# A change to a kernel

A Trainium2 kernel in raw Bass. Each change is traced through the code before it is run; then its result is given, and at the end why.

## The inputs

From the reference program:

~~~python
D_MODEL = 2048
BATCH = 1
SEQ = 1024
DEPTH = 1
CHUNK = 64
N_MEM = 256
EPS = 1e-6
ROPE_THETA = 10000.0
A_HEADS = 16
A_KV_HEADS = 2
A_GROUP = A_HEADS // A_KV_HEADS
A_HEAD_DIM = 64
A_WINDOW = 128
A_WIN_CHUNKS = A_WINDOW // CHUNK
A_WIDTH = A_HEADS * A_HEAD_DIM
B_HEADS = 4
B_NOPE = 128
B_ROPE = 64
B_V = 128
B_Q_RANK = 512
B_KV_RANK = 256
B_WIDTH = B_HEADS * B_V
Q_BLOCK = 128
M_HEADS = 4
M_HEAD_DIM = 128
M_WIDTH = M_HEADS * M_HEAD_DIM
MIX_WIDTH = A_WIDTH + B_WIDTH + M_WIDTH
IN_SPLITS = (A_WIDTH, A_KV_HEADS * A_HEAD_DIM, A_KV_HEADS * A_HEAD_DIM, A_WIDTH,
             B_Q_RANK, B_KV_RANK, B_ROPE, B_WIDTH,
             M_WIDTH, M_WIDTH)
IN_WIDTH = sum(IN_SPLITS)
kernel_name = 'hybrid_swa_mla_memxattn_gated_layer'
_drawn_inputs = setup_inputs
def setup_inputs(seed: int = 0) -> dict:
    key = jax.random.key(seed)
    ks = jax.random.split(key, 24)
    def nrm(k, shape, scale):
        return jax.random.normal(k, shape, dtype=jnp.float32) * scale
    def gain(k, shape):
        return 1.0 + 0.02 * jax.random.normal(k, shape, dtype=jnp.float32)
    x = nrm(ks[0], (BATCH, SEQ, D_MODEL), 1.0)
    mem = nrm(ks[1], (BATCH, N_MEM, D_MODEL), 1.0)
    offset = jax.random.randint(ks[2], (BATCH, 1), 0, 16, dtype=jnp.int32) * CHUNK
    positions = (offset + jnp.arange(SEQ, dtype=jnp.int32)[None, :]).astype(jnp.int32)
    return {
        'x': x,
        'mem': mem,
        'positions': positions,
        'g_in': gain(ks[3], (DEPTH, D_MODEL)),
        'w_in': nrm(ks[4], (DEPTH, D_MODEL, IN_WIDTH), D_MODEL ** -0.5),
        'a_g_q': gain(ks[5], (DEPTH, A_HEAD_DIM)),
        'a_g_k': gain(ks[6], (DEPTH, A_HEAD_DIM)),
        'a_sinks': nrm(ks[7], (DEPTH, A_HEADS), 0.5),
        'b_g_cq': gain(ks[8], (DEPTH, B_Q_RANK)),
        'b_w_q_up': nrm(ks[9], (DEPTH, B_Q_RANK, B_HEADS * (B_NOPE + B_ROPE)), B_Q_RANK ** -0.5),
        'b_g_ckv': gain(ks[10], (DEPTH, B_KV_RANK)),
        'b_w_kv_up': nrm(ks[11], (DEPTH, B_KV_RANK, B_HEADS * (B_NOPE + B_V)), B_KV_RANK ** -0.5),
        'b_g_q_nope': gain(ks[12], (DEPTH, B_NOPE)),
        'b_g_q_rope': gain(ks[13], (DEPTH, B_ROPE)),
        'b_g_k_nope': gain(ks[14], (DEPTH, B_NOPE)),
        'b_g_k_rope': gain(ks[15], (DEPTH, B_ROPE)),
        'm_g_mem': gain(ks[16], (DEPTH, D_MODEL)),
        'm_w_kv': nrm(ks[17], (DEPTH, D_MODEL, 2 * M_WIDTH), D_MODEL ** -0.5),
        'm_g_q': gain(ks[18], (DEPTH, M_HEAD_DIM)),
        'm_g_k': gain(ks[19], (DEPTH, M_HEAD_DIM)),
        'w_o': nrm(ks[20], (DEPTH, MIX_WIDTH, D_MODEL), MIX_WIDTH ** -0.5),
    }
def setup_inputs(seed=0):
    import zlib
    import numpy as np
    out = dict(_drawn_inputs(seed))
    spreads = {}
    factors = {'g_in': 8.0,
     'a_g_q': 8.0,
     'a_g_k': 8.0,
     'a_sinks': 8.0,
     'b_g_cq': 8.0,
     'b_g_ckv': 8.0,
     'b_g_q_nope': 8.0,
     'b_g_q_rope': 8.0,
     'b_g_k_nope': 8.0,
     'b_g_k_rope': 8.0,
     'm_g_mem': 8.0,
     'm_g_q': 8.0,
     'm_g_k': 8.0}
    for name, (base, spread) in spreads.items():
        noise = np.random.default_rng([zlib.crc32(name.encode()), seed]).standard_normal(out[name].shape)
        drawn = base * np.exp(spread * noise) if base else spread * noise
        out[name] = __import__('jax').numpy.asarray(drawn.astype(out[name].dtype))
    for name, factor in factors.items():
        out[name] = (out[name] * factor).astype(out[name].dtype)
    return out
~~~

## The kernel

This version passes the check below. Parts that the changes do not touch are left out, as marked.

~~~python
from contextlib import ExitStack
import concourse.bass as bass
import numpy as np
from concourse import mybir
F32 = mybir.dt.float32
F32R = mybir.dt.float32r
I32 = mybir.dt.int32
ALU = mybir.AluOpType
ACT = mybir.ActivationFunctionType
X = mybir.AxisListType.X
P = 128
D = 2048
SEQ = 1024
KT = D // P
TT = SEQ // P
HALF = 512
NMEM = 256
CHUNK = 64
NCHUNK = SEQ // CHUNK
AH, AKV, AD = 16, 2, 64
AJ = AH // AKV
BH, BN, BR, BV = 4, 128, 64, 128
BQR, BKVR = 512, 256
MH, MD = 4, 128
EPS = 1e-6
# ... lines 26 to 31 left out
ROUND = 1.5 * 2.0 ** 23
_C1 = 6.28125
_C2 = float(np.round((TWO_PI - _C1) * 2.0 ** 20) / 2.0 ** 20)
TWO_PI_PARTS = (_C1, _C2, TWO_PI - _C1 - _C2)
G_KV, G_CQ, G_AQ0, G_AQ1, G_MQ, G_GATE0 = 0, 1, 2, 3, 4, 5
# ... lines 37 to 44 stand in the diff
SPLIT = 2
def wait(e, sem, value):
    if isinstance(value, int) and value <= 0:
        return
    e.wait_ge(sem, value)
class Steps:
    def __init__(self, engine, sem):
        self.engine, self.sem, self.n = engine, sem, 0
    def did(self, ins):
        ins.then_inc(self.sem, 1)
        self.n = self.n + 1
    def settle(self):
        self.engine.wait_ge(self.sem, self.n)
def pipelined(engine, n, body, steps=(), tail=2):
    before = [s.n for s in steps]
    body(0)
    per = [s.n - b for s, b in zip(steps, before)]
    with engine.Fori(1, n - tail) as i:
        for s, b, k in zip(steps, before, per):
            s.n = i * k + b
        body(i)
    for last in range(n - tail, n):
# ... lines 67 to 72 stand in the diff
    with ExitStack() as ctx:
        def sem(name):
            return ctx.enter_context(nc.semaphore(name))
        top = [(nc.sbuf_base + 31) // 32 * 32]
        def region(size):
# ... lines 78 to 81 left out
        def at(name, shape, dt, offset):
            return nc.alloc_sbuf_tensor_at(name, shape, dt, offset=offset)
        R0, R1 = region(KT * SEQ * 4), region(KT * SEQ * 4)
        WRAW = region(RAW * 4096)
        WHI, WLO = region(SPLIT * 4096), region(SPLIT * 4096)
        RS, RT = region(16384), region(16384)
        def small(name, shape, dt=F32):
            size = int(np.prod(shape[1:])) * 4
            return at(name, shape, dt, region((size + 31) // 32 * 32))
# ... lines 91 to 96 left out
                return t
            return place
        h_hi = at("h_hi", [P, KT, SEQ], F32R, R0)
        h_lo = at("h_lo", [P, KT, SEQ], F32R, R1)
        x_raw = at("x_raw", [P, KT, SEQ], F32, R1)
# ... lines 102 to 111 stand in the diff
        kr_t = at("kr_t", [P, TT, 1, 32], F32, R0 + 46080)
        mixed = at("mixed", [P, KT, SEQ], F32, R1)
        w_raw = at("w_raw", [P, RAW, 1024], F32, WRAW)
        w_hi = at("w_hi", [P, SPLIT, 1024], F32R, WHI)
        w_lo = at("w_lo", [P, SPLIT, 1024], F32R, WLO)
        S = at("S", [P, 8, HALF], F32, RS)
        T = at("T", [P, 8, HALF], F32, RT)
# ... lines 119 to 123 left out
        ident = small("ident", [P, P])
        cos = small("cos", [P, TT, 32])
        sin = small("sin", [P, TT, 32])
        tab_at = top[0]
# ... lines 128 to 133 left out
        ms_col = small("ms_col", [P, 2])
        cols = small("cols", [P, 2 * KT + 2])
        g_x, g_mem = cols[:, 0:KT], cols[:, KT:2 * KT]
        g_qn, g_kn = cols[:, 2 * KT:2 * KT + 1], cols[:, 2 * KT + 1:2 * KT + 2]
        row_names = (("a_g_q", AD), ("a_g_k", AD), ("b_g_cq", BQR), ("b_g_ckv", BKVR), ("b_g_q_rope", BR),
                     ("b_g_k_rope", BR), ("m_g_q", MD), ("m_g_k", MD), ("invf", 32))
        row_gains = small("row_gains", [P, sum(n for _, n in row_names)])
# ... lines 141 to 146 stand in the diff
        mhalf = small("mhalf", [P, 1])
        kmT = at("kmT", [P, MH, NMEM], F32, rs_row_at)
        vM = at("vM", [P, 2, MH * MD], F32, tab_at)
        ss = small("ss", [P, 64])
        rr = small("rr", [P, 64])
# ... lines 152 to 184 left out
        ps = ctx.enter_context(nc.psum_tensor("ps", [P, 8, HALF], F32))
        def scratch(name, shape):
            return nc.dram_tensor(name, shape, F32, kind="Internal").ap()
# ... lines 188 to 192 left out
        km_s = scratch("km_s", [NMEM, HALF])
        vm_s = scratch("vm_s", [NMEM, HALF])
        row_s = scratch("row_s", [3, SEQ])
        w_loaded = [sem(f"w_loaded{i}") for i in range(RAW)]
        hi_ready, lo_ready, w_used = sem("hi_ready"), sem("lo_ready"), sem("w_used")
        x0_loaded = [sem(f"x0_loaded{i}") for i in range(2)]
        x_loaded = [sem(f"x_loaded{i}") for i in range(KT // 2)]
        h_hi_ready, h_lo_ready = sem("h_hi_ready"), sem("h_lo_ready")
        sq_ready, sq_used, sum_ready = sem("sq_ready"), sem("sq_used"), sem("sum_ready")
        row_stored, col_loaded, col_ready = sem("row_stored"), sem("col_loaded"), sem("col_ready")
        rs_stored, rs_row_loaded = sem("rs_stored"), sem("rs_row_loaded")
        consts_loaded, pool_consts = sem("consts_loaded"), sem("pool_consts")
        angles_ready, trig_ready = sem("angles_ready"), sem("trig_ready")
        acc_done, acc_free, mem_done, mem_free = sem("acc_done"), sem("acc_free"), sem("mem_done"), sem("mem_free")
        t_square, t_ready = sem("t_square"), sem("t_ready")
# ... lines 208 to 216 stand in the diff
        u_loaded = [sem(f"u_loaded{i}") for i in range(2)]
        u_turned, u_chi, u_clo, u_up_q, u_up, u_sq = (
            sem("u_turned"), sem("u_chi"), sem("u_clo"), sem("u_up_q"), sem("u_up"), sem("u_sq"))
        u_q_out, u_kv_out = sem("u_q_out"), sem("u_kv_out")
        u_ms, u_rr, u_done, u_qn, u_kn, u_qr = (
# ... lines 222 to 237 left out
        N_CONSTS = 4
        block = ctx.enter_context(nc.Block())
        NTOK = G_MEM0
        POST_MEM = NTOK
        NPOST = NTOK + 2
# ... lines 243 to 249 stand in the diff
            def load_w(n, slot, first=False):
                if not first:
                    sp.wait_ge(hi_ready, n - (RAW - 1))
                    sp.wait_ge(lo_ready, n - (RAW - 1))
                sp.dma_start(w_raw[:, slot, :], io["w"][n]).then_inc(w_loaded[slot], 16)
            def load_x(k2):
                sp.dma_start(x_raw[:, 2 * k2:2 * k2 + 2, :],
                             io["xT"][2 * k2:2 * k2 + 2].rearrange("k p s -> p k s")).then_inc(x_loaded[k2], 16)
            load_w(0, 0, first=True)
            for k in range(2):
                sp.dma_start(x_raw[:, k, :], io["xT"][k]).then_inc(x0_loaded[k], 16)
# ... lines 261 to 265 left out
            mid = CH_OUT // RAW * RAW
            with sp.Fori(1, mid // RAW) as i:
                for s in range(RAW):
                    load_w(i * RAW + s, s)
            n = mid
# ... lines 271 to 277 stand in the diff
                sp.dma_start(u_in[:, t % 2, 0:BQR], cq_s[t * P:(t + 1) * P, :]).then_inc(u_loaded[t % 2], 16)
                sp.dma_start(u_in[:, t % 2, BQR:], kv_s[t * P:(t + 1) * P, 256:]).then_inc(u_loaded[t % 2], 16)
            sp.wait_ge(w_used, CH_OUT)
            sp.wait_ge(t_stored, 16 * NPOST)
            sp.dma_start(a_kn[:], kv_s[:, 0:P].rearrange("(t p) n -> p t n", p=P)).then_inc(kn_loaded, 16)
            sp.dma_start(c_km[:], km_s.rearrange("(t p) n -> p t n", p=P)).then_inc(km_loaded, 16)
            aq = aq_s.rearrange("s a n -> s (a n)")
            def load_q(c, par):
                wait(sp, A.turned, c - 1)
                sp.dma_start(a_q[:, par, :], aq[bass.ds(c * CHUNK, CHUNK), :]).then_inc(A.q_loaded[par], 16)
            def load_v(c, par):
                wait(sp, A.pv, c - 1)
                row = max(c - 1, 0) if isinstance(c, int) else c - 1
                sp.dma_start(a_v[:, par, :], kv_s[bass.ds(row * CHUNK, P), P:2 * P]).then_inc(a_v_loaded[par], 16)
# ... lines 292 to 299 left out
            sp.wait_ge(u_done, TT)
            sp.dma_start(vM[:], vm_s.rearrange("(t p) n -> p t n", p=P)).then_inc(vm_loaded, 16)
# ... lines 302 to 325 left out
        def _(pool):
            steps = Steps(pool, pool_sem)
# ... lines 328 to 339 left out
            def rms_col(wave, sums, width, col):
                row = sum_row[:, 0:width]
                steps.did(g.partition_all_reduce(row, sums, P, bass.bass_isa.ReduceOp.add))
                steps.settle()
                pool.dma_start(row_s[wave:wave + 1, 0:width], row[0:1, :]).then_inc(row_stored, 16)
                pool.wait_ge(row_stored, 16 * (wave + 1))
                pool.dma_start(col[:], row_s[wave, 0:width].rearrange("(t p) -> p t", p=P),
                               allow_slow_non_contiguous=True).then_inc(col_loaded, 16)
                pool.wait_ge(col_loaded, 16 * (wave + 1))
                steps.did(g.tensor_scalar(col[:], col[:], 1.0 / D, EPS, ALU.mult, ALU.add))
                steps.settle()
                g.tensor_tensor(col[:], col[:], mhalf[:].to_broadcast([P, width // P]), ALU.pow).then_inc(col_ready, 1)
                pool.wait_ge(col_ready, wave + 1)
            roots = [0]
            def root(width):
                pool.wait_ge(ms_ready, roots[0] + 1)
                g.tensor_tensor(rr[:, 0:width], ss[:, 0:width], mhalf[:].to_broadcast([P, width]),
                                ALU.pow).then_inc(rr_ready, 1)
                roots[0] += 1
            pool.wait_ge(sq_used, KT)
# ... lines 360 to 363 left out
            pool.dma_start(rs_row[:], row_s[2:3, :].to_broadcast([P, SEQ])).then_inc(rs_row_loaded, 16)
            rows = lambda a: a.rearrange("(t p) n -> p t n", p=P)
            for post in range(NTOK):
                if post in ROOTS:
                    root(ROOTS[post])
                if post < G_GATE0:
                    dst = {G_KV: kv_s, G_CQ: cq_s, G_AQ0: aq_s[:, 0, :], G_AQ1: aq_s[:, 1, :],
                           G_MQ: mq_s}[post]
                    dst, src = rows(dst), T[:]
                else:
                    j = 4 * (post - G_GATE0)
# ... lines 375 to 390 stand in the diff
                               ).then_inc(uq_loaded, 16)
            root(8)
            for q in range(2):
                pool.wait_ge(w_used, CH_MEM + CPG + 2 + q)
# ... lines 395 to 401 stand in the diff
            pool.wait_ge(u_up, TT)
            pool.wait_ge(u_done, TT)
            for i in range(NCHUNK // 2):
                wait(pool, A.gates_loaded, 16 * i)
                wait(pool, A.gated, 2 * i - 4)
                tok = slice(i * P, (i + 1) * P)
                pool.dma_start(mixed[:, 0:AJ, tok], gate_s[0:AJ, :, tok].rearrange("j p s -> p j s")
                               ).then_inc(A.gates_loaded, 16)
            for h in range(BH):
                wait(pool, B.gates_loaded, 16 * h)
                pool.wait_ge(A.gated, NCHUNK - 2 * (BH - h))
                pool.dma_start(mixed[:, AJ + h, :], gate_s[AJ + h]).then_inc(B.gates_loaded, 16)
            for i in range(TT // 2):
                wait(pool, M.gates_loaded, 16 * i)
                pool.wait_ge(B.gated, TT * (i + 1) - 1)
                tok = slice(2 * i * P, 2 * (i + 1) * P)
# ... lines 418 to 422 left out
            for og in range(OUT_GROUPS + 2):
                if og >= 2:
                    buf = (S, T)[og % 2]
                    parts = 1 if og - 2 < OUT_GROUPS - 1 else 4
                    for part in range(parts):
                        a, b = TT * part // parts, TT * (part + 1) // parts
                        pool.wait_ge(acc_free, TT * (NTOK + og - 2) + b)
# ... lines 430 to 436 left out
        def gate_sigmoid(act, a, group):
            act.wait_ge(acc_free, TT * (group + 1))
            act.wait_ge(t_stored, 16 * group)
            a.activation(T[:], S[:], ACT.Sigmoid).then_inc(t_square, 1)
        @block.scalar
        def _(act):
            a = nc.scalar
            act.dma_start(cols[:], io["cols"]).then_inc(g_loaded, 16)
            def high(n):
                act.wait_ge(w_loaded[n % RAW], 16 * (n // RAW + 1))
                wait(act, w_used, n - SPLIT + 1)
                a.activation(w_hi[:, n % SPLIT, :], w_raw[:, n % RAW, :], ACT.Copy).then_inc(hi_ready, 1)
# ... lines 449 to 452 left out
            act.wait_ge(g_loaded, 16)
            for c in range(CPG):
                high(c)
                for k in X_TILES[c]:
                    act.wait_ge(x_loaded[k // 2] if k >= 2 else x0_loaded[k], 16)
                    a.activation(h_hi[:, k, :], x_raw[:, k, :], ACT.Copy, scale=g_x[:, k:k + 1]).then_inc(h_hi_ready, 1)
# ... lines 459 to 461 left out
                    a.activation(sq, x_raw[:, k, :], ACT.Square).then_inc(sq_ready, 1)
            def evacuate(group):
                if group == 0:
                    act.wait_ge(col_ready, 1)
                wait(act, t_ready, group)
                for t in range(TT):
                    if t < TT - 1:
                        act.wait_ge(acc_done, (TT - 1) * group + t + 1)
                    else:
                        act.wait_ge(w_used, CPG * (group + 1))
                    a.activation(S[:, t, :], ps[:, t, :], ACT.Copy, scale=rs_col[:, t:t + 1]).then_inc(acc_free, 1)
                if group == 0:
                    act.wait_ge(sq_used, KT)
                else:
# ... lines 476 to 509 stand in the diff
            def up_in(t):
                act.wait_ge(u_turned, t + 1)
                wait(act, u_up, t - 1)
                a.activation(c_hi[:, t % 2].rearrange("p k s -> p (k s)"),
                             ps[:, 0:2, :].rearrange("p a n -> p (a n)")[:, 0:768], ACT.Copy).then_inc(u_chi, 1)
# ... lines 515 to 517 left out
            for m in range(2):
                if m == 0:
                    act.wait_ge(col_ready, 2)
                act.wait_ge(t_ready, NTOK + m)
                for t in range(2):
                    act.wait_ge(mem_done, m + 1) if t == 0 else act.wait_ge(w_used, CH_MEM + CPG * (m + 1))
                    a.activation(S[:, t, :], ps[:, MEM_BANKS[m][t], :], ACT.Copy, scale=ms_col[:, t:t + 1]
# ... lines 525 to 532 stand in the diff
                    act.wait_ge(zeroed, 2)
                    for g in range(2):
                        rows = slice(64 * g, 64 * g + 64)
                        a.activation(krT[rows, g, :], ps[rows, 3:5, :].rearrange("p a n -> p (a n)"), ACT.Copy).then_inc(kr_kept, 1)
                    act.wait_ge(uq_loaded, 32)
                    a.activation(uq_hi[:], uq_raw[:], ACT.Copy).then_inc(up_hi, 1)
                    high(n + 6)
                    act.wait_ge(ukv_loaded, 32)
                    a.activation(ukv_hi[:], ukv_raw[:], ACT.Copy).then_inc(up_hi, 1)
                    high(n + 7)
                    up_in(0)
            def up_out(t):
                if t == 0:
                    act.wait_ge(t_ready, NTOK)
                    act.wait_ge(t_stored, 16 * NTOK)
                act.wait_ge(u_up_q, t + 1)
                wait(act, u_done, t - 1)
# ... lines 550 to 552 left out
                a.activation(u_out[:, t % 2, 768:1280], ps[:, 4, :], ACT.Copy).then_inc(u_kv_out, 1)
                a.activation(vB[:, t, :], ps[:, 5, :], ACT.Copy).then_inc(u_kv_out, 1)
            def up_square(t):
                wait(act, u_kn, t - 1)
                act.wait_ge(u_q_out, t + 1)
                act.wait_ge(u_kv_out, 2 * (t + 1))
                a.activation(u_fin[:, t % 2], u_out[:, t % 2], ACT.Square).then_inc(u_sq, 1)
            def up_keep(t):
# ... lines 561 to 565 left out
                a.activation(qnT[:, :, t * P:(t + 1) * P], ps[:, 6, :].rearrange("p (h s) -> p h s", h=BH), ACT.Copy,
                             scale=g_qn).then_inc(u_qn_kept, 1)
# ... lines 568 to 574 left out
            banks = lambda a, b: ps[:, a:b, :].rearrange("p a n -> p (a n)")
# ... lines 576 to 580 left out
            def exponents(at_, c, par):
                act.wait_ge(at_.max, c + 1)
                wait(act, at_.p_turned, c - 1)
                if at_ is A:
                    a.activation(st[:, par, 4, :], st[:, par, 4, :], ACT.Exp, scale=SCALE_A)
                    for e in range(8):
                        ins = a.activation(a_p[:, par, e, :], ps[:, 2 + 2 * par + e // 4, e % 4 * P:(e % 4 + 1) * P],
                                           ACT.Exp, bias=st[:, par, 1, e:e + 1], scale=SCALE_A,
                                           accum_out=st[:, par, 2, e:e + 1])
# ... lines 590 to 668 left out
        def _(dve):
            v = nc.vector
            steps = Steps(dve, dve_sem)
# ... lines 672 to 674 left out
            def low(n):
                dve.wait_ge(hi_ready, n + 1)
                wait(dve, w_used, n - SPLIT + 1)
                v.tensor_tensor(w_lo[:, n % SPLIT, :], w_raw[:, n % RAW, :], w_hi[:, n % SPLIT, :].bitcast(F32),
                                ALU.subtract).then_inc(lo_ready, 1)
# ... lines 680 to 732 left out
            def mean_squares(pieces):
                for view, a, b, width in pieces:
                    steps.did(v.tensor_reduce(ss[:, a:b], view, X, ALU.add))
                steps.settle()
                for i, (view, a, b, width) in enumerate(pieces):
                    ins = v.tensor_scalar(ss[:, a:b], ss[:, a:b], 1.0 / width, EPS, ALU.mult, ALU.add)
                    if i + 1 < len(pieces):
                        steps.did(ins)
                        steps.settle()
                    else:
                        ins.then_inc(ms_ready, 1)
                roots[0] += 1
# ... lines 745 to 748 left out
            def post(group):
                out = []
                if group == G_KV:
                    out.append(angles)
                    heads = lambda a: a[:, :, 0:128].rearrange("p t (h d) -> p t h d", h=AKV)
# ... lines 754 to 771 left out
                elif group in (G_AQ0, G_AQ1):
                    heads = lambda a: a.rearrange("p t (h d) -> p t h d", h=8)
# ... lines 774 to 793 left out
                elif group in (G_CQ, G_MQ):
                    n, width, gain = (TT, BQR, g_cq) if group == G_CQ else (4 * TT, MD, g_mq)
                    flat = lambda a: a.rearrange("p t (h d) -> p (t h) d", d=width)
                    def squares():
                        dve.wait_ge(t_square, group + 1)
# ... lines 799 to 807 left out
                else:
                    out += [wait_a_chunk, wait_a_chunk, lambda: dve.wait_ge(t_square, group + 1)]
                    def finish():
                        return (v.tensor_tensor(T[:], T[:], S[:], ALU.mult))
                out.append(lambda: (finish().then_inc(t_ready, 1), dve.wait_ge(t_ready, group + 1)))
                return out
            def gate_out(group):
# ... lines 815 to 869 stand in the diff
                                       rr[:, 0:8].unsqueeze(2).to_broadcast([P, TT, BR]), ALU.mult))
                if c in (6, 7):
                    for k in range(3 * c - 18, 3 * c - 15):
                        rotary(kr_b[:], kr_d[:, :, 0:1, :], 1, k, kr_t[:])
# ... lines 874 to 877 left out
            for g in range(2):
                rows = slice(64 - 64 * g, 128 - 64 * g)
                v.memset(krT[rows, g, :], 0.0).then_inc(zeroed, 1)
            def up_in(t):
                dve.wait_ge(u_chi, t + 1)
                v.tensor_tensor(c_lo[:, t % 2].rearrange("p k s -> p (k s)"),
                                ps[:, 0:2, :].rearrange("p a n -> p (a n)")[:, 0:768],
                                c_hi[:, t % 2].rearrange("p k s -> p (k s)").bitcast(F32), ALU.subtract
                                ).then_inc(u_clo, 1)
# ... lines 887 to 898 stand in the diff
            dve.wait_ge(up_hi, 1)
            v.tensor_tensor(uq_lo[:], uq_raw[:], uq_hi[:].bitcast(F32), ALU.subtract).then_inc(up_lo, 1)
            low(n + 7)
            up_in(0)
            dve.wait_ge(up_hi, 2)
            v.tensor_tensor(ukv_lo[:], ukv_raw[:], ukv_hi[:].bitcast(F32), ALU.subtract).then_inc(up_lo, 1)
            dve.wait_ge(mem_free, 4)
            dve.wait_ge(t_stored, 16 * (NTOK + 1))
            v.tensor_copy(T[:, 0:2, :], S[:, 0:2, :]).then_inc(t_ready, 1)
            tables(g_qr)
            def up_squares(t):
                rope, nope = u_fin[:, t % 2, 0:256], u_fin[:, t % 2, 256:1280]
                dve.wait_ge(u_sq, t + 1)
                wait(dve, u_rr, t)
# ... lines 913 to 917 left out
                v.tensor_scalar(ss[:, 8:12], ss[:, 8:12], 1.0 / BR, EPS, ALU.mult, ALU.add).then_inc(u_ms, 1)
# ... lines 919 to 1053 left out
            def add_residual(og):
                buf = (S, T)[og % 2]
                dve.wait_ge(res_loaded[og % 2], 16 * (og // 2 + 1))
                for t in range(TT):
                    if t < TT - 1:
                        dve.wait_ge(acc_done, (TT - 1) * (NTOK + og) + t + 1)
                    else:
                        dve.wait_ge(w_used, CH_OUT + CPG * (og + 1))
                    v.tensor_tensor(buf[:, t, :], ps[:, t, :], buf[:, t, :], ALU.add).then_inc(acc_free, 1)
# ... lines 1063 to 1070 left out
            add_residual(OUT_GROUPS - 1)
        @block.tensor
        def _(pe):
            mm = nc.tensor.matmul
            def three(out, a_hi, a_lo, b_hi, b_lo, start, stop):
# ... lines 1076 to 1082 stand in the diff
                    for kk in range(2):
# ... lines 1084 to 1091 stand in the diff
                                ct, half = b // 2, b % 2
                                col = slice(kk * HALF + ct * P, kk * HALF + (ct + 1) * P)
                                tok = slice(half * HALF, (half + 1) * HALF)
                                ins = three(ps[:, b, :], w_hi[:, slot, col], w_lo[:, slot, col],
                                            h_hi[:, k, tok], h_lo[:, k, tok], k == 0, k == KT - 1)
                            else:
# ... lines 1098 to 1123 stand in the diff
                wait(pe, u_clo, t)
                for k in range(6):
                    ins = turn(ps[:, k // 4, k % 4 * P:(k % 4 + 1) * P], u_in[:, t % 2, k * P:(k + 1) * P], ident[:])
                ins.then_inc(u_turned, 1)
            for m in range(2):
                for c in range(CPG):
                    n = CH_MEM + CPG * m + c
                    pe.wait_ge(lo_ready, n + 1)
                    for kk in range(2):
                        k = 2 * c + kk
                        if m == 0:
# ... lines 1135 to 1142 stand in the diff
                            if k == KT - 1 and t == 0:
                                ins.then_inc(mem_done, 1)
                    ins.then_inc(w_used, 1)
# ... lines 1146 to 1158 stand in the diff
                        ins.then_inc(kr_turned, 1)
            def up(t):
                hi, lo = c_hi[:, t % 2], c_lo[:, t % 2]
                pe.wait_ge(u_clo, t + 1)
                if t == 0:
                    pe.wait_ge(kr_kept, 2)
                    pe.wait_ge(up_lo, 2)
                    pe.wait_ge(mem_free, 4)
                wait(pe, u_q_out, t)
                wait(pe, u_qr_kept, t - 2)
# ... lines 1169 to 1172 left out
                wait(pe, u_kv_out, 2 * t)
# ... lines 1174 to 1178 left out
            def up_back(t):
# ... lines 1180 to 1182 left out
                wait(pe, u_qr_kept, t)
                wait(pe, u_q_out, min(t + 3, TT))
# ... lines 1185 to 1207 left out
            def score(at_, c, par):
                bank = 2 + 2 * par
                if at_ is A:
                    keys = slice(max(c - 1, 0) * CHUNK, max(c - 1, 0) * CHUNK + P)
                    for jp in range(AJ // 2):
                        for g in range(AKV):
                            rows = slice(64 * g, 64 * g + 64)
# ... lines 1215 to 1357 left out
def kernel(x, mem, positions, g_in, w_in, a_g_q, a_g_k, a_sinks, b_g_cq, b_w_q_up, b_g_ckv, b_w_kv_up, b_g_q_nope,
# ... lines 1359 to 1362 left out
    tiles = lambda a: a.reshape(-1, P, a.shape[-1])
    x0, mem0 = f(x)[0], f(mem)[0]
    w = f(w_in)[0]
    cuts = np.cumsum([AH * AD, AKV * AD, AKV * AD, AH * AD, BQR, BKVR, BR, BH * BV, MH * MD, MH * MD])
    aq, ak, av, ag, cq, ckv, kr, bg, mq, mg = np.split(w, cuts[:-1], axis=1)
    paired = lambda a: a.reshape(a.shape[0], AKV, AJ, AD).transpose(0, 2, 1, 3).reshape(a.shape[0], -1)
    wo = f(w_o)[0]
    wo = np.concatenate([paired(wo[:AH * AD].T).T, wo[AH * AD:]], 0)
    def chunks(a):
# ... lines 1372 to 1380 stand in the diff
    assert stream.shape[0] == NCH
    q_up = f(b_w_q_up)[0].reshape(BQR, BH, BN + BR)
    q_up = np.concatenate([q_up[:, :, :BN].reshape(BQR, -1), q_up[:, :, BN:].reshape(BQR, -1)], 1)
# ... lines 1384 to 1390 stand in the diff
        "cols": np.concatenate([f(g_in)[0].reshape(KT, P).T, f(m_g_mem)[0].reshape(KT, P).T, f(b_g_q_nope).T,
                                f(b_g_k_nope).T], 1),
        "rows": np.concatenate([f(a_g_q), f(a_g_k), f(b_g_cq), f(b_g_ckv), f(b_g_q_rope), f(b_g_k_rope), f(m_g_q),
                                f(m_g_k), (10000.0 ** (-np.arange(0, AD, 2, dtype=np.float64) / AD)
                                           ).astype(np.float32)[None]], 1),
    }
    nc = bacc.Bacc("TRN2", target_bir_lowering=False, num_devices=1)
    sent, io = {}, {}
    for name, a in arrays.items():
        a = np.ascontiguousarray(a)
        sent[f"in_{name}"] = a
        io[name] = nc.dram_tensor(f"in_{name}", a.shape, mybir.dt.from_np(a.dtype), kind="ExternalInput").ap()
    io["y"] = nc.dram_tensor("out_y", (SEQ, D), F32, kind="ExternalOutput").ap()
# ... lines 1404 to 1406 left out
~~~

## The check

Each version is built for the chip and then run in the instruction-level simulator with its race detector on. The run must end, and the outputs must be finite and agree with the reference within bounds. A version can fail by a data race, a semaphore race, a deadlock, NaN or inf, wrong values, a read of memory that it has not written, or a refusal by the build. The simulator fills memory that was never written with NaN and refuses most reads of bytes that still belong to an earlier tile. The race detector takes semaphore waits and drains, with what follows from them, as order. Queue order serves between TensorE's matmuls and transposes, except in the row-tile case below; on another engine it does not order a compute instruction's write after an earlier compute instruction's read, whatever the distance. It also counts as data races, when nothing orders them, two engines on one PSUM bank and 32-partition quadrant, reads included; two matmuls from different row tiles of one tiling mode into one bank and quadrant; and two Pool instructions in which different Q7 cores both read or both write the same 16 partitions, the cores being counted from each operand's start partition. A wait on an engine's compute instruction covers its earlier compute instructions. Most reads of SBUF or PSUM bytes last written under another tensor's name are refused, padding included.

## Change 1, to the kernel above

~~~diff
--- before.py
+++ after.py
@@ -37,8 +37,9 @@
 NGATE = 4
 G_MEM0 = G_GATE0 + NGATE
 CPG = KT // 2
-CH_KR = G_MEM0 * CPG
-CH_MEM = CH_KR + 1
+G_LAST = G_MEM0 - 1
+CH_KR = G_LAST * CPG
+CH_MEM = G_MEM0 * CPG + 2
 CH_OUT = CH_MEM + 2 * CPG
 NCH = CH_OUT + (D // HALF) * CPG
 RAW = 3
@@ -67,6 +68,8 @@
         for s, b, k in zip(steps, before, per):
             s.n = b + last * k
         body(last)
+def first(group):
+    return CPG * group + (2 if group == G_LAST else 0)
 def below(c, n):
     return c < n if isinstance(c, int) else True
 def layer(nc, io):
@@ -102,10 +105,9 @@
         m_hi = at("m_hi", [P, KT, NMEM], F32R, R0)
         m_lo = at("m_lo", [P, KT, NMEM], F32R, R1)
         mem_raw = at("mem_raw", [P, KT, NMEM], F32, R1)
-        m_sq = at("m_sq", [P, KT, NMEM], F32, R0 + 16384)
-        m_sums = at("m_sums", [P, NMEM], F32, R1 + 20480)
-        m_parts = at("m_parts", [P, 4, NMEM], F32, R1 + 16384)
-        kr_a = at("kr_a", [BR, SEQ], F32, R0 + 33792)
+        m_nat = at("m_nat", [P, 2, D], F32, R0 + 16384)
+        mk_sq = at("mk_sq", [P, 2, HALF], F32, R0 + 16384)
+        mk_out = at("mk_out", [P, 2, HALF], F32, R0 + 20480)
         kr_b = at("kr_b", [P, TT, 1, BR], F32, R0 + 37888)
         kr_c = at("kr_c", [P, TT, BR], F32, R0 + 39936)
         kr_d = at("kr_d", [P, TT, 2, BR], F32, R0 + 41984)
@@ -141,6 +143,8 @@
         ends = np.cumsum([n for _, n in row_names])
         g_aq, g_ak, g_cq, g_ckv, g_qr, g_kr, g_mq, g_mk, invf = (
             row_gains[:, int(e) - n:int(e)] for e, (_, n) in zip(ends, row_names))
+        kr_a = at("kr_a", [P, SEQ], F32, tab_at)
+        stack = small("stack", [P, BR])
         sinks = small("sinks", [P, AJ])
         posi = small("posi", [P, TT], I32)
         pos = small("pos", [P, TT])
@@ -208,9 +212,9 @@
         t_stored, ms_ready, rr_ready = sem("t_stored"), sem("ms_ready"), sem("rr_ready")
         dve_sem, pool_sem = sem("dve_steps"), sem("pool_steps")
         mem_loaded = [sem(f"mem_loaded{i}") for i in range(4)]
-        m_hi_ready, m_lo_ready, m_squared = sem("m_hi_ready"), sem("m_lo_ready"), sem("m_squared")
-        g_loaded = sem("g_loaded")
-        h_quarter_used = sem("h_quarter_used")
+        m_hi_ready, m_lo_ready, m_summed = sem("m_hi_ready"), sem("m_lo_ready"), sem("m_summed")
+        mem_nat_loaded, gate_part = sem("mem_nat_loaded"), sem("gate_part")
+        g_loaded, stacked = sem("g_loaded"), sem("stacked")
         kr_raw, kr_back, kr_nat, kr_sq, kr_norm, kr_turned, kr_kept = (
             sem("kr_raw"), sem("kr_back"), sem("kr_nat"), sem("kr_sq"), sem("kr_norm"), sem("kr_turned"), sem("kr_kept"))
         uq_loaded, ukv_loaded, up_hi, up_lo = sem("uq_loaded"), sem("ukv_loaded"), sem("up_hi"), sem("up_lo")
@@ -243,7 +247,8 @@
         ROOTS = {G_KV: 24, G_CQ: 8, G_AQ0: 64, G_AQ1: 64, G_MQ: 32}
         OUT_GROUPS = D // HALF
         X_TILES = ((0, 1), (2, 3), (4, 5, 6), (7, 8, 9), (10, 11, 12), (13, 14, 15), (), ())
-        MEM_BANKS = ((5, 6), (7, 2))
+        MEM_BANKS = ((3, 4), (5, 6))
+        LAST_BANKS = (2, 3, 4, 5, 6, 7, 0, 1)
         BSTEPS = [(h, t) for h in range(BH) for t in range(TT)]
         @block.sync
         def _(sp):
@@ -271,7 +276,7 @@
             while n < CH_OUT:
                 load_w(n, n % RAW)
                 n += 1
-            sp.wait_ge(w_used, CH_KR + 1)
+            sp.wait_ge(w_used, CH_MEM)
             for t in range(TT):
                 if t >= 2:
                     sp.wait_ge(u_turned, t - 1)
@@ -375,16 +380,20 @@
                     dst = gate_s[j:j + 4].rearrange("c p s -> p c s")
                     src = T[:].rearrange("p (c h) n -> p c (h n)", h=2)
                 if post == NTOK - 1:
-                    pool.wait_ge(h_quarter_used, 1)
+                    pool.wait_ge(w_used, first(G_LAST) + 2)
                     for q in range(4):
                         pool.dma_start(mem_raw[:, 4 * q:4 * q + 4, :], io["memT"][4 * q:4 * q + 4].rearrange("k p s -> p k s")
                                        ).then_inc(mem_loaded[q], 16)
+                    pool.wait_ge(w_used, first(G_LAST) + 4)
+                    pool.dma_start(m_nat[:], io["mem"].rearrange("t p n -> p t n")).then_inc(mem_nat_loaded, 16)
+                    pool.wait_ge(m_summed, 2)
+                    steps.did(g.tensor_scalar(ms_col[:], ms_col[:], 1.0 / D, EPS, ALU.mult, ALU.add))
+                    steps.settle()
+                    g.tensor_tensor(ms_col[:], ms_col[:], mhalf[:].to_broadcast([P, 2]), ALU.pow).then_inc(col_ready, 1)
+                    root(8)
                 pool.wait_ge(t_ready, post + 1)
                 pool.dma_start(dst, src).then_inc(t_stored, 16)
-            root(8)
-            pool.wait_ge(sum_ready, 1)
-            rms_col(1, m_sums[:], NMEM, ms_col)
-            pool.wait_ge(w_used, CH_KR + 1)
+            pool.wait_ge(w_used, CH_MEM)
             for q in range(2):
                 pool.wait_ge(w_used, CH_MEM + CPG - 1 + q)
                 pool.dma_start(uq_raw[:, 2 * q:2 * q + 2, :], io["w_q_up"][2 * q:2 * q + 2].rearrange("k p n -> p k n")
@@ -395,7 +404,7 @@
                 pool.dma_start(ukv_raw[:, q, :], io["w_kv_up"][q]).then_inc(ukv_loaded, 16)
             for m in range(2):
                 pool.wait_ge(t_ready, POST_MEM + m + 1)
-                pool.dma_start(rows(km_s if m == 0 else vm_s), T[:, 0:2, :]).then_inc(t_stored, 16)
+                pool.dma_start(rows(km_s if m == 0 else vm_s), mk_out[:] if m == 0 else T[:, 0:2, :]).then_inc(t_stored, 16)
             for t in range(TT):
                 pool.wait_ge(u_ms, t + 1)
                 g.tensor_tensor(rr[:, 0:12], ss[:, 0:12], mhalf[:].to_broadcast([P, 12]), ALU.pow).then_inc(u_rr, 1)
@@ -476,34 +485,45 @@
                     act.wait_ge(t_stored, 16 * group)
                 act.wait_ge(acc_free, TT * (group + 1))
                 a.activation(T[:], S[:], ACT.Square).then_inc(t_square, 1)
-            for group in range(1, NTOK + 1):
-                for c in range(CPG if group < NTOK else 1):
-                    high(CPG * group + c)
+            def memory_high(q):
+                act.wait_ge(mem_loaded[q], 16)
+                for k in range(4 * q, 4 * q + 4):
+                    a.activation(m_hi[:, k, :], mem_raw[:, k, :], ACT.Copy, scale=g_mem[:, k:k + 1]
+                                 ).then_inc(m_hi_ready, 1)
+            def memory_square(t):
+                act.wait_ge(mem_nat_loaded, 16)
+                a.activation(m_nat[:, t, :], m_nat[:, t, :], ACT.Square, accum_out=ms_col[:, t:t + 1]).then_inc(m_summed, 1)
+            for group in range(1, NTOK):
+                if group == G_LAST:
+                    high(CH_KR)
+                    high(CH_KR + 1)
+                for c in range(CPG):
+                    high(first(group) + c)
                     if c == 0 and group - 1 < G_GATE0:
                         evacuate(group - 1)
+                    if c == 0 and group == G_LAST:
+                        act.wait_ge(w_used, CH_KR + 2)
+                        a.activation(kr_a[:], ps[:, 0:2, :].rearrange("p a n -> p (a n)"), ACT.Copy).then_inc(kr_raw, 1)
                     if c == 1 and group == 1:
                         act.wait_ge(angles_ready, 1)
                         for tile in (sin, cos):
                             a.activation(tile[:], tile[:], ACT.Sin).then_inc(trig_ready, 1)
                     if c == 1 and group - 1 >= G_GATE0:
                         gate_sigmoid(act, a, group - 1)
+                    if c >= 4 and group == G_LAST:
+                        memory_high(c - 4)
+                    if c >= 6 and group == G_LAST:
+                        memory_square(c - 6)
+            def gate_sigmoid_part(q):
+                if q == 0:
+                    act.wait_ge(acc_free, TT * NTOK)
+                    act.wait_ge(t_stored, 16 * G_LAST)
+                a.activation(T[:, 2 * q:2 * q + 2, :], S[:, 2 * q:2 * q + 2, :], ACT.Sigmoid).then_inc(gate_part, 1)
             high(CH_MEM)
-            gate_sigmoid(act, a, NTOK - 1)
-            act.wait_ge(consts_loaded, 16 * N_CONSTS)
-            act.wait_ge(h_quarter_used, 2)
-            def memory_parts(q):
-                act.wait_ge(mem_loaded[q], 16)
-                part = slice(4 * q, 4 * q + 4)
-                a.activation(m_sq[:, part, :], mem_raw[:, part, :], ACT.Square).then_inc(m_squared, 1)
-                for k in range(4 * q, 4 * q + 4):
-                    a.activation(m_hi[:, k, :], mem_raw[:, k, :], ACT.Copy, scale=g_mem[:, k:k + 1]
-                                 ).then_inc(m_hi_ready, 1)
-            for q in range(4):
-                memory_parts(q)
-            act.wait_ge(w_used, CH_KR + 1)
-            a.activation(kr_a[:], ps[0:BR, 0:2, :].rearrange("p a n -> p (a n)"), ACT.Copy).then_inc(kr_raw, 1)
             for c in range(1, CPG):
                 high(CH_MEM + c)
+                if c <= 4:
+                    gate_sigmoid_part(c - 1)
                 if c == 3:
                     act.wait_ge(kr_nat, 1)
                     a.activation(kr_c[:], kr_b[:, :, 0, :], ACT.Square).then_inc(kr_sq, 1)
@@ -525,8 +545,7 @@
                                  ).then_inc(mem_free, 1)
                 if m == 0:
                     act.wait_ge(mem_free, 2)
-                    act.wait_ge(t_stored, 16 * NTOK)
-                    a.activation(T[:, 0:2, :], S[:, 0:2, :], ACT.Square).then_inc(t_square, 1)
+                    a.activation(mk_sq[:], S[:, 0:2, :], ACT.Square).then_inc(t_square, 1)
                     for k in range(n + 3, n + 6):
                         high(k)
                     act.wait_ge(kr_turned, 1)
@@ -815,55 +834,65 @@
                 if group == G_GATE0:
                     dve.wait_ge(rs_row_loaded, 16)
                 dve.wait_ge(t_ready, group)
-                for b in range(8):
-                    if b < 7:
-                        dve.wait_ge(acc_done, 7 * group + b + 1)
+                for i, b in enumerate(range(8) if group < G_LAST else LAST_BANKS):
+                    if i < 7:
+                        dve.wait_ge(acc_done, 7 * group + i + 1)
                     else:
-                        dve.wait_ge(w_used, CPG * (group + 1))
+                        dve.wait_ge(w_used, first(group) + CPG)
                     half = b % 2
                     v.tensor_tensor(S[:, b, :], ps[:, b, :], rs_row[:, half * HALF:(half + 1) * HALF], ALU.mult
                                     ).then_inc(acc_free, 1)
                 dve.wait_ge(acc_free, 8 * (group + 1))
-            for group in range(1, NTOK + 1):
-                todo = post(group - 1)
-                if group == NTOK:
-                    low(CPG * group)
-                    gate_out(group - 1)
-                    break
-                for c in range(CPG):
-                    low(CPG * group + c)
-                    if c == 0 and group - 1 >= G_GATE0:
-                        gate_out(group - 1)
-                    if c >= 1:
-                        for step in todo[2 * c - 2:2 * c]:
-                            step()
-                assert len(todo) <= 2 * (CPG - 1)
-            def memory_parts(q):
+            def low_kr(n):
+                dve.wait_ge(hi_ready, n + 1)
+                second = lambda a, slot: a[:, slot, :].rearrange("p (k o d) -> p k o d", o=2, d=BR)[:, :, 1, :]
+                v.tensor_tensor(second(w_hi, n % SPLIT), second(w_raw, n % RAW), second(w_hi, n % SPLIT).bitcast(F32),
+                                ALU.subtract).then_inc(lo_ready, 1)
+            def memory_low(q):
                 for k in range(4 * q, 4 * q + 4):
                     dve.wait_ge(m_hi_ready, k + 1)
                     v.scalar_tensor_tensor(out=m_lo[:, k, :], in0=mem_raw[:, k, :], scalar=g_mem[:, k:k + 1],
                                            in1=m_hi[:, k, :].bitcast(F32), op0=ALU.mult, op1=ALU.subtract
                                            ).then_inc(m_lo_ready, 1)
-                dve.wait_ge(m_squared, q + 1)
-                steps.did(v.tensor_reduce(m_parts[:, q, :], m_sq[:, 4 * q:4 * q + 4, :].rearrange("p k s -> p s k"), X,
-                                          ALU.add))
+            for group in range(1, NTOK):
+                todo = post(group - 1)
+                if group == G_LAST:
+                    low_kr(CH_KR)
+                    gate_out(group - 1)
+                    low_kr(CH_KR + 1)
+                for c in range(CPG):
+                    low(first(group) + c)
+                    if c == 0 and G_GATE0 <= group - 1 < G_LAST - 1:
+                        gate_out(group - 1)
+                    if c >= 1:
+                        for step in todo[2 * c - 2:2 * c]:
+                            step()
+                    if group == G_LAST and c == 3:
+                        v.tensor_tensor(stack[:], ident[:, 0:BR], ident[:, BR:2 * BR], ALU.add).then_inc(stacked, 1)
+                    if group == G_LAST and c >= 4:
+                        memory_low(c - 4)
+                assert len(todo) <= 2 * (CPG - 1)
+            def gate_part_out(q):
+                dve.wait_ge(gate_part, q + 1)
+                part = slice(2 * q, 2 * q + 2)
+                return v.tensor_tensor(T[:, part, :], T[:, part, :], S[:, part, :], ALU.mult)
             low(CH_MEM)
-            for step in todo:
-                step()
-            for q in range(4):
-                memory_parts(q)
-            steps.settle()
-            v.tensor_reduce(m_sums[:], m_parts[:].rearrange("p q s -> p s q"), X, ALU.add).then_inc(sum_ready, 1)
+            gate_out(G_LAST)
             for c in range(1, CPG):
                 low(CH_MEM + c)
                 if c == 2:
                     dve.wait_ge(kr_back, 1)
                     v.tensor_tensor(kr_b[:, :, 0, :], ps[:, 2, :].rearrange("p (t d) -> p t d", t=TT),
                                     rs_col[:].unsqueeze(2).to_broadcast([P, TT, BR]), ALU.mult).then_inc(kr_nat, 1)
+                if c == 4:
                     tables(g_kr)
                 if c == 3:
                     dve.wait_ge(kr_sq, 1)
                     mean_squares([(kr_c[:], 0, 8, BR)])
+                if c in (2, 3, 5, 6):
+                    ins = gate_part_out((2, 3, 5, 6).index(c))
+                    if c == 6:
+                        ins.then_inc(t_ready, 1)
                 if c == 5:
                     rooted()
                     do(v.tensor_tensor(kr_b[:, :, 0, :], kr_b[:, :, 0, :],
@@ -887,12 +916,12 @@
             low(n + 2)
             low(n + 3)
             heads = lambda a: a[:, 0:2, :].rearrange("p t (h d) -> p (t h) d", d=MD)
-            dve.wait_ge(t_square, NTOK + 1)
-            mean_squares([(heads(T), 0, 8, MD)])
+            dve.wait_ge(t_square, NTOK)
+            mean_squares([(mk_sq[:].rearrange("p t (h d) -> p (t h) d", d=MD), 0, 8, MD)])
             low(n + 4)
             rooted()
             do(v.tensor_tensor(heads(S), heads(S), rr[:, 0:8].unsqueeze(2).to_broadcast([P, 8, MD]), ALU.mult))
-            v.tensor_tensor(heads(T), heads(S), g_mk.unsqueeze(1).to_broadcast([P, 8, MD]), ALU.mult
+            v.tensor_tensor(mk_out[:].rearrange("p t (h d) -> p (t h) d", d=MD), heads(S), g_mk.unsqueeze(1).to_broadcast([P, 8, MD]), ALU.mult
                             ).then_inc(t_ready, 1)
             low(n + 5)
             low(n + 6)
@@ -1076,7 +1105,7 @@
                 mm(out, a_hi, b_hi, start=start, stop=False)
                 mm(out, a_hi, b_lo, start=False, stop=False)
                 return mm(out, a_lo, b_hi, start=False, stop=stop)
-            def token_group(g, n0, tok_parts=None, gates=False, slot0=0):
+            def token_group(g, n0, tok_parts=None, gates=False, slot0=0, banks=tuple(range(8))):
                 for c in range(CPG):
                     slot, n = (slot0 + c) % SPLIT, n0 + c
                     pe.wait_ge(lo_ready, n + 1)
@@ -1084,8 +1113,10 @@
                         k = 2 * c + kk
                         if tok_parts is not None:
                             pe.wait_ge(h_lo_ready, tok_parts + k + 1)
-                        for b in range(8):
-                            if k == 0:
+                        for i, b in enumerate(banks):
+                            if k == 0 and b < banks[0]:
+                                pe.wait_ge(kr_raw, 1)
+                            elif k == 0:
                                 wait(pe, acc_free, g * 8 + (b - 7))
                             w = slice(kk * HALF, (kk + 1) * HALF)
                             if gates:
@@ -1098,26 +1129,28 @@
                                 tok = slice(b * P, (b + 1) * P)
                                 ins = three(ps[:, b, :], h_hi[:, k, tok], h_lo[:, k, tok],
                                             w_hi[:, slot, w], w_lo[:, slot, w], k == 0, k == KT - 1)
-                            if k == KT - 1 and b < 7:
+                            if k == KT - 1 and i < 7:
                                 ins.then_inc(acc_done, 1)
                     ins.then_inc(w_used, 1)
             token_group(0, 0, tok_parts=0)
             with pe.Fori(1, G_GATE0) as g:
                 token_group(g, g * CPG)
-            with pe.Fori(G_GATE0, NTOK) as g:
+            with pe.Fori(G_GATE0, G_LAST) as g:
                 token_group(g, g * CPG, gates=True)
-            pe.wait_ge(lo_ready, CH_KR + 1)
-            slot = CH_KR % SPLIT
-            pe.wait_ge(acc_free, 8 * (NTOK - 1) + 2)
+            pe.wait_ge(acc_free, 8 * (G_LAST - 1) + 2)
             for k in range(KT):
-                w = slice(k * BR, (k + 1) * BR)
+                n, w = CH_KR + k // CPG, slice(k % CPG * P, (k % CPG + 1) * P)
+                if k % CPG == 0:
+                    pe.wait_ge(lo_ready, n + 1)
                 for half in range(2):
                     tok = slice(half * HALF, (half + 1) * HALF)
-                    ins = three(ps[0:BR, half, :], w_hi[:, slot, w], w_lo[:, slot, w], h_hi[:, k, tok], h_lo[:, k, tok],
-                                k == 0, k == KT - 1)
-                if k in (KT // 4 - 1, KT // 2 - 1):
-                    ins.then_inc(h_quarter_used, 1)
-            ins.then_inc(w_used, 1)
+                    pair = w_hi[:, n % SPLIT, w]
+                    mm(ps[:, half, :], pair, h_hi[:, k, tok], start=(k == 0), stop=(k == KT - 1))
+                    ins = mm(ps[0:BR, half, :], pair[:, 0:BR], h_lo[:, k, tok], start=False, stop=(k == KT - 1),
+                             skip_group_check=True)
+                if k % CPG == CPG - 1:
+                    ins.then_inc(w_used, 1)
+            token_group(G_LAST, first(G_LAST), gates=True, slot0=first(G_LAST) % SPLIT, banks=LAST_BANKS)
             turn = nc.tensor.transpose
             def up_in(t):
                 pe.wait_ge(u_loaded[t % 2], 32 * (t // 2 + 1))
@@ -1135,8 +1168,7 @@
                             pe.wait_ge(m_lo_ready, k + 1)
                         for t in range(2):
                             if k == 0:
-                                pe.wait_ge(acc_free, 8 * NTOK)
-                                wait(pe, kr_nat, m)
+                                pe.wait_ge(acc_free, 8 * G_LAST + 3 if m == 0 else 8 * NTOK)
                             tok, w = slice(t * P, (t + 1) * P), slice(kk * HALF, (kk + 1) * HALF)
                             ins = three(ps[:, MEM_BANKS[m][t], :], m_hi[:, k, tok], m_lo[:, k, tok], w_hi[:, n % SPLIT, w],
                                         w_lo[:, n % SPLIT, w], k == 0, k == KT - 1)
@@ -1146,13 +1178,16 @@
                     if (m, c) == (0, 1):
                         pe.wait_ge(pool_consts, 1)
                         pe.wait_ge(kr_raw, 1)
+                        pe.wait_ge(stacked, 1)
                         for t in range(TT):
-                            ins = turn(ps[:, 2, t * BR:(t + 1) * BR], kr_a[:, t * P:(t + 1) * P], ident[0:BR, 0:BR])
+                            ins = mm(ps[:, 2, t * BR:(t + 1) * BR], kr_a[:, t * P:(t + 1) * P], stack[:], start=True,
+                                     stop=True)
                         ins.then_inc(kr_back, 1)
                     if (m, c) == (1, 6):
                         up_in(0)
                     if (m, c) == (1, 3):
                         pe.wait_ge(kr_norm, 1)
+                        pe.wait_ge(mem_free, 2)
                         for t in range(TT):
                             ins = turn(ps[:, 3 + t // 4, t % 4 * P:(t % 4 + 1) * P],
                                        kr_d[:, t].rearrange("p a d -> p (a d)"), ident[:])
@@ -1372,9 +1407,11 @@
         a = a.reshape(CPG, 2, P, -1, HALF)
         return a.transpose(3, 0, 2, 1, 4).reshape(-1, P, 2 * HALF)
     front = np.concatenate([ak, av, ckv, cq, paired(aq), mq, paired(ag), bg, mg], 1)
+    front = chunks(front)
     stream = np.concatenate([
-        chunks(front),
-        kr.reshape(KT, P, BR).transpose(1, 0, 2).reshape(1, P, KT * BR),
+        front[:CH_KR],
+        np.concatenate([kr, kr], 1).reshape(2, CPG, P, P).transpose(0, 2, 1, 3).reshape(2, P, CPG * P),
+        front[CH_KR:],
         chunks(f(m_w_kv)[0]),
         chunks(wo),
     ], 0)
@@ -1384,7 +1421,7 @@
     kv_up = f(b_w_kv_up)[0].reshape(BKVR, BH, BN + BV)
     kv_up = np.concatenate([kv_up[:, :, :BN].reshape(BKVR, -1), kv_up[:, :, BN:].reshape(BKVR, -1)], 1)
     arrays = {
-        "w": stream, "xT": tiles(x0.T), "memT": tiles(mem0.T), "x": x0,
+        "w": stream, "xT": tiles(x0.T), "memT": tiles(mem0.T), "mem": tiles(mem0), "x": x0,
         "w_q_up": tiles(q_up), "w_kv_up": tiles(kv_up),
         "positions": f(positions)[0].reshape(TT, P).T.astype(np.int32),
         "sinks": f(a_sinks)[0].reshape(AKV, AJ // 2, 2).transpose(2, 0, 1).reshape(2, AJ),
~~~

### Trace

1. The diff, in order.
- Constants: NTOK = G_MEM0 = 9, G_LAST = 8, CH_KR = 64, CH_MEM = 74, CH_OUT = 90, NCH = 122; `first(8)` = 66.
- Buffers: `m_nat`, `mk_sq`, `mk_out` in R0; `kr_a` becomes [P, SEQ] at `tab_at`; `stack` is new.
- Semaphores: `m_summed`, `mem_nat_loaded`, `gate_part`, `stacked` are added; `m_squared`, `h_quarter_used` go.
- Banks: MEM_BANKS (3,4),(5,6); LAST_BANKS starts at 2.
- Sync: wait on w_used CH_MEM.
- Pool: `ms_col` root and kr root move inside post 8; the km store reads `mk_out`.
- ACT: kr before group 8, memory work inside it, last gate in four parts, mk square into `mk_sq` without its `t_stored` wait.
- DVE: `low_kr`, `memory_low`, `gate_part_out`, tables at c 4.
- PE: paired kr matmul, bank order, stack matmul.
- Host: duplicated kr columns, `mem` array.

2. Does the stream agree with the counts? 64 front chunks, 2 kr, 8 front, 16 memory and 32 output make 122 = NCH. With RAW = 3, `mid` = 90, so the `while` runs zero trips. Slots are n % 2 on all three engines: 64→0, 65→1, 66→0, 74→0. Consistent.

3. Is the paired kr product right? Columns 0:64 of each 128 hold hi; `low_kr` overwrites 64:128 with raw − hi. The first matmul gives hi·h_hi in rows 0–63 and lo·h_hi in rows 64–127; the second adds hi·h_lo to rows 0–63, after bits were set by `start=(k == 0)`. `stack` = ident[:,0:64] + ident[:,64:128] sums row d and row d+64. The value is complete. `low_kr` waits `hi_ready` n+1, and ACT's copy had waited w_used n−1, so the slot is free of PE reads.

4. Can banks 0 and 1 clash? PE's kr waits acc_free 58, which is banks 0 and 1 of group 7 in `gate_out(7)`. Group 8 then starts at bank 2: acc_free 64 + 2 − 7 = 59, exactly bank 2; bank 7 waits 64. Banks 0 and 1 wait `kr_raw`, raised by ACT's copy after w_used 66. `high(66)` needs only w_used 65, so no cycle. Closed.

5. Memory banks. m = 0 waits acc_free 67: the order 2,3,4 makes the third evacuation bank 4. m = 1 waits 72. Bank 2 for the stack matmul was freed at 65. The kr transposes into 3,4 wait `mem_free` 2. All ordered.

6. Overlays. `mem_raw` and `m_hi` take h tiles k 0–3, done at w_used 68; the pool waits `first(G_LAST) + 2` = 68. `m_nat` spans R0+16384 to 32768, k 4–7, and waits 70. ACT `memory_high(0)` at c 4 has already issued high(70), and the loads need only 68, so no deadlock. `memory_square` at c 6 and 7 needs w_used 70, also reachable. `m_nat` gets squared in place, and `ms_col` is [token mod 128, tile], matching `tiles(mem0)`. ACT's later `mk_sq` write over `m_nat` follows m_summed → pool → col_ready 2.

7. `kr_a` at `tab_at`: PE reads it at (0,1), `kr_back` follows, DVE waits that at c 2 and rewrites tables only at c 4. Lines 128 to 133 are left out; `kr_a` has the same 4096 bytes as `vM`.

8. The gate parts. ACT part 0 waits acc_free 72 and t_stored 128; pool issues the post 7 store before its memory waits. DVE multiplies parts at c 2, 3, 5, 6, and c 6 raises t_ready to 9. Pool's `root(8)` precedes the post 8 store, but needs only `ms_ready` from c 3, so it ends. t_square reaches 8 from groups 0–7, then 9 from `mk_sq`; DVE waits NTOK = 9. Counts agree.

9. The removed wait: `act.wait_ge(t_stored, 16 * NTOK)` went with the squares leaving T. Did it also keep the stores on `t_stored` one at a time? Until now each next store had it: t_ready g+1 rests on an ACT step that waited t_stored 16·g. For example t_ready 9 rests on `gate_part`, which waited 128, so 128 is complete when post 8's store is issued.

10. The same for the km store. Pool issues post 8's store (128→144), waits w_used 74, 81, 82, issues uq loads, `root(8)`, ukv loads, then `pool.wait_ge(t_ready, POST_MEM + m + 1)` = 10 and issues the km store on the same semaphore. t_ready 10 is DVE's write of `mk_out`, behind `rooted()` and t_square 9; t_square 9 is ACT's `mk_sq` after `mem_free` 2, which needs t_ready 9 and col_ready 2. None of these waits t_stored 144. So the post 8 and km stores can both be in flight, each adding 16.

11. Does a wait look between them? DVE's `16 * (NTOK + 1)` = 160 needs both in full, and the vm store follows it. But `up_out(0)` on ACT has `act.wait_ge(t_stored, 16 * NTOK)` = 144. Is ACT there already behind 160? Its earlier waits (`kr_turned`, `up_hi` partners, `u_turned`, t_ready 10) do not include t_ready 11, which carries 160; the wait on `u_up_q` comes after it. So 144 can be met by the km store's 16 increments, or a mix, while post 8's read of T goes on, unless an earlier wait of ACT already shows post 8's store complete. The Trainium skill says of DMAs that completion is not FIFO per issuing engine and that two in flight sharing a semaphore let one fill the other's count. Both being on Pool's queue does not order their increments.

12. Could queue distance close it? Several loads and part of the second memory group lie between, so finishing order is likely in time, but time alone does not establish it, and the detector takes waits and drains as order. Values would probably still be right.

13. Ranking: bank order, overlays, counts and kr arithmetic close by quoted lines. The open question is the wait for 144 on `t_stored`, which two unordered stores may satisfy after the removed ACT wait. It rests on the structure rather than on timing. The forecast is a semaphore race at that wait; residual doubt lies in left-out lines.

Verdict before the run: it fails with a semaphore race (chance of passing: 22 in 100).

### Result

The version passed the check. It also gave the right result on a Trainium2 chip.

## Why change 1 passed

A near version deadlocked:

~~~text
DeadlockException: Deadlock detected!
simulate(): machine quiescent with 45 timeline(s) still parked — deadlock:
  core 0 I-1001: parked on SemWait { wait: SyncWait { sync_type: semaphore, id: 105, ant_name: Some("w_used"), wait_mode: sem_ge_imm, wait_value: Some(87), wait_reg: None }, receive_overhead_ns: 8 }
  core 0 I-2321: parked on SemWait { wait: SyncWait { sync_type: semaphore, id: 134, ant_name: Some("t_square"), wait_mode: sem_ge_imm, wait_value: Some(10), wait_reg: None }, receive_overhead_ns: 7 }
[cut]
~~~

From that version to this one:

~~~diff
--- before.py
+++ after.py
@@ -917,5 +917,5 @@
             low(n + 3)
             heads = lambda a: a[:, 0:2, :].rearrange("p t (h d) -> p (t h) d", d=MD)
-            dve.wait_ge(t_square, NTOK + 1)
+            dve.wait_ge(t_square, NTOK)
             mean_squares([(mk_sq[:].rearrange("p t (h d) -> p (t h) d", d=MD), 0, 8, MD)])
             low(n + 4)
~~~

The count on `t_square` could most easily have broken. The last gate no longer uses `gate_sigmoid`; `gate_sigmoid_part` increments `gate_part`. Groups 0 to 7 give eight increments, and the square into `mk_sq` gives the ninth. `dve.wait_ge(t_square, NTOK)`, with NTOK = 9, matches.

The near version waited for `NTOK + 1`. Its message shows `t_square` parked at 10, which nothing can reach. The parked wait stands before `low(n + 4)`. On DVE n is likely 82 (CH_MEM + CPG), so chunks up to 85 are lowered and chunk 86 never is. PE then leaves `w_used` at 86. The message's `w_used` 87 is likely ACT in `high(n + 6)`, chunk 88, through `wait(act, w_used, n - SPLIT + 1)`. The deciding rule, that a wait's value must not exceed the increments issued, comes from the code and is confirmed by the message.

The other risks close on printed lines: `kr_raw` guards banks 0 and 1, `acc_free` 67 and 72 guard the memory banks, and `w_used` 68 and 70 guard the overlays.

The trace in hindsight. Steps 11 and 13 went wrong. Step 11 says "144 can be met by the km store's 16 increments, or a mix", and step 13 makes that the forecast. The Trainium skill's DMA page warns of such a mix for two DMAs in flight, but ACT has here already waited for `uq_loaded` 32 and `ukv_loaded` 32, and that the detector would report it was assumed: both stores leave from Pool, and no run reported a race there. Why the detector accepted it is not printed. The first alternative in step 11 does not follow even from that page: both stores span 128 partitions and so use all 16 engines, and an engine's increment lands only after that engine's earlier writes, so the sixteen km increments cannot all come before those of post 8; by the same rule a mix across engines is not left either, since ACT waits for `uq_loaded` 32 and `ukv_loaded` 32 before 144, and Pool issues those loads on its queue after post 8's store. No printed wait on 144 separates the two stores, so both can still be in flight, but ACT's wait for 144 comes after its waits for those loads. One right result on the chip does not by itself exclude a mix; these waits do.

Step 12 itself granted that the finish order is likely by time. Step 8 counted `t_square` to 9 correctly, which closes the near version's fault, yet step 13 gave that closed count little weight. The other recounted numbers hold: 58, 59, 67, 68, 70, 72 and `mid` = 90.

To carry over. When a change moves one producer to a new semaphore, recount every later wait on the old one; before forecasting a race from two DMA stores on one count, separate what the DMA page warns of from what the checker is known to report.
